# A change to a kernel

A Trainium2 kernel in raw Bass. Each change is traced through the code before it is run; then its result is given, and at the end why.

## The inputs

From the reference program:

~~~python
D_MODEL = 2048
BATCH = 1
SEQ = 256
DEPTH = 2
HEAD_DIM = 128
N_HEADS = D_MODEL // HEAD_DIM
MIX_WIDTH = N_HEADS * HEAD_DIM
N_SB_HEADS = N_HEADS // 2
N_FOX_HEADS = N_HEADS - N_SB_HEADS
SB_WIDTH = N_SB_HEADS * HEAD_DIM
FOX_WIDTH = N_FOX_HEADS * HEAD_DIM
P_IN = 3 * SB_WIDTH + 4 * FOX_WIDTH + N_FOX_HEADS
D_FF = (11 * D_MODEL) // 4
N_EXPERTS = 8
TOP_K = 2
D_FF_EXPERT = D_MODEL // 2
BLOCK_Q = 128
N_QUERY_CHUNKS = 8
NORM_EPS = 1e-6
kernel_name = "hybrid_stickbreak_fox_moe_trunk"
_drawn_inputs = setup_inputs
def setup_inputs(seed: int = 0) -> dict:
    key = jax.random.key(seed)
    ks = jax.random.split(key, 20)
    n_dense = (DEPTH + 1) // 2
    n_moe = DEPTH // 2
    nrm = jax.random.normal
    f32 = jnp.float32
    def gain(k, shape):
        return 1.0 + 0.02 * nrm(k, shape, f32)
    return {
        "x": nrm(ks[0], (BATCH, SEQ, D_MODEL), f32),
        "attn_norm": gain(ks[1], (DEPTH, D_MODEL)),
        "w_in": nrm(ks[2], (DEPTH, D_MODEL, P_IN), f32) * D_MODEL ** -0.5,
        "b_forget": 0.1 * nrm(ks[3], (DEPTH, N_FOX_HEADS), f32),
        "fox_q_norm": gain(ks[4], (DEPTH, HEAD_DIM)),
        "fox_k_norm": gain(ks[5], (DEPTH, HEAD_DIM)),
        "sb_out_norm": gain(ks[6], (DEPTH, SB_WIDTH)),
        "fox_out_norm": gain(ks[7], (DEPTH, FOX_WIDTH)),
        "w_out": nrm(ks[8], (DEPTH, MIX_WIDTH, D_MODEL), f32) * MIX_WIDTH ** -0.5,
        "ffn_norm": gain(ks[9], (DEPTH, D_MODEL)),
        "dense_w_gate": nrm(ks[10], (n_dense, D_MODEL, D_FF), f32) * D_MODEL ** -0.5,
        "dense_w_up": nrm(ks[11], (n_dense, D_MODEL, D_FF), f32) * D_MODEL ** -0.5,
        "dense_w_down": nrm(ks[12], (n_dense, D_FF, D_MODEL), f32) * D_FF ** -0.5,
        "router_w": nrm(ks[13], (n_moe, D_MODEL, N_EXPERTS), f32) * D_MODEL ** -0.5,
        "moe_w_gate": nrm(ks[14], (n_moe, N_EXPERTS, D_MODEL, D_FF_EXPERT), f32) * D_MODEL ** -0.5,
        "moe_w_up": nrm(ks[15], (n_moe, N_EXPERTS, D_MODEL, D_FF_EXPERT), f32) * D_MODEL ** -0.5,
        "moe_w_down": nrm(ks[16], (n_moe, N_EXPERTS, D_FF_EXPERT, D_MODEL), f32) * D_FF_EXPERT ** -0.5,
        "final_norm": gain(ks[17], (D_MODEL,)),
    }
def setup_inputs(seed=0):
    import zlib
    import numpy as np
    out = dict(_drawn_inputs(seed))
    spreads = {}
    factors = {'fox_q_norm': 7.249, 'fox_k_norm': 4.584, 'fox_out_norm': 2.913, 'final_norm': 2.826}
    for name, (base, spread) in spreads.items():
        noise = np.random.default_rng([zlib.crc32(name.encode()), seed]).standard_normal(out[name].shape)
        drawn = base * np.exp(spread * noise) if base else spread * noise
        out[name] = __import__('jax').numpy.asarray(drawn.astype(out[name].dtype))
    for name, factor in factors.items():
        out[name] = (out[name] * factor).astype(out[name].dtype)
    return out
~~~

## The kernel

This version passes the check below. Parts that the changes do not touch are left out, as marked.

~~~python
from contextlib import ExitStack
import concourse.bass as bass
from concourse import mybir
F32 = mybir.dt.float32
F32R = mybir.dt.float32r
U32 = mybir.dt.uint32
ALU = mybir.AluOpType
ACT = mybir.ActivationFunctionType
AX = mybir.AxisListType
P = 128
COLS = 512
BLOCKS = 2
UNIT_CHUNKS = 2
# ... lines 14 to 25 left out
    def up(self):
        self.n += 1
        return self.n if self.i is None else self.i * self.per + self.n
# ... lines 29 to 35 left out
def lin(const, per=0, i=None):
    return const if i is None else i * per + const
def trunk(nc, x, attn_norm, w_in, b_forget, fox_q_norm, fox_k_norm, sb_out_norm, fox_out_norm, w_out,
          ffn_norm, dense_w_gate, dense_w_up, dense_w_down, router_w, moe_w_gate, moe_w_up, moe_w_down,
          final_norm, out):
    D = x.shape[2]
    DEPTH = w_in.shape[0]
    CH = D // P
    HEADS = sb_out_norm.shape[1] // P
    W = sb_out_norm.shape[1]
    EXPERTS = router_w.shape[2]
# ... lines 47 to 49 left out
    NCOL = D // COLS
    GC = COLS // P
    JOB_UNITS = CH // UNIT_CHUNKS
# ... lines 53 to 61 left out
    OUT_FIRST, OUT_LAST = (0, JOB_UNITS - 2), (JOB_UNITS - 3, JOB_UNITS - 1)
# ... lines 63 to 73 left out
    GROUPS = [dense_w_gate.shape[2] // COLS, EXPERTS * F_EXP // COLS]
# ... lines 75 to 90 left out
    MAX_PASSES = EXPERTS + (2 * BLOCKS * P - EXPERTS) // P
    TABLE = 16
# ... lines 93 to 96 left out
    ATT_USES = (NJ + 2 * NCOL) // 2
    att_uses = [0, ATT_USES + 3 * GROUPS[0]]
    ffn_uses = [u + ATT_USES for u in att_uses]
# ... lines 100 to 108 left out
    with ExitStack() as ctx:
        def sb(name, shape, dt=F32):
            return ctx.enter_context(nc.sbuf_tensor(name, shape, dt))
        def sem(name):
            return ctx.enter_context(nc.semaphore(name))
        raw = sb("raw", [P, RAW_SLOTS, TILE_UNITS, UNIT_CHUNKS, COLS])
        w_hi = sb("w_hi", [P, SPLIT_SLOTS, UNIT_CHUNKS, COLS], F32R)
        w_lo = sb("w_lo", [P, SPLIT_SLOTS, UNIT_CHUNKS, COLS], F32R)
        h = sb("h", [P, BLOCKS, D])
        a_hi = sb("a_hi", [P, CH, BLOCKS * P], F32R)
        a_lo = sb("a_lo", [P, CH, BLOCKS * P], F32R)
        o_hi = sb("o_hi", [P, CH, BLOCKS * P], F32R)
        o_lo = sb("o_lo", [P, CH, BLOCKS * P], F32R)
        scr = sb("scr", [P, 4 * COLS])
# ... lines 123 to 127 left out
        nat = sb("nat", [P, 4, BLOCKS, COLS])
# ... lines 129 to 131 left out
        eg = sb("eg", [P, BLOCKS, COLS])
# ... lines 133 to 153 left out
        ss, rr, xx, tt = (sm[:, 2 * n:2 * n + 2] for n in range(4))
        hss, hr, hx, ht = (sm[:, 8 + 8 * n:16 + 8 * n] for n in range(4))
        sums = sm[:, 56:56 + BLOCKS * NCOL].rearrange("p (b c) -> p b c", b=BLOCKS)
# ... lines 157 to 160 left out
        rt_logits = eg[0:EXPERTS, 0, 0:BLOCKS * P]
# ... lines 162 to 179 left out
        home = sb("home", [P, 4], U32)
        hits = ob[:].rearrange("p a n -> p (a n)")[:, 0:TABLE * EXPERTS].rearrange("p (t e) -> p t e", t=TABLE)
        table_f = sb("table_f", [P, TABLE])
        table = sb("table", [P, TABLE + 1], mybir.dt.int32)
        flat = lambda t: t[:].rearrange("p c n -> p (c n)")
        x_hi, x_lo = (flat(t)[:, 0:D].rearrange("p (c n) -> p c n", c=CH) for t in (a_hi, a_lo))
# ... lines 186 to 202 stand in the diff
        loaded = [sem(f"loaded{s}") for s in range(RAW_SLOTS)]
        hi_ready = sem("hi_ready")
        lo_ready = sem("lo_ready")
        pool_ready = sem("pool_ready")
        used = sem("used")
        free = [sem(f"free{s}") for s in range(2)]
        x_in = [sem(f"x_in{c}") for c in range(NCOL)]
# ... lines 210 to 218 left out
        sq_cols = sem("sq_cols")
        ss_sum = sem("ss_sum")
        ss_ready = sem("ss_ready")
# ... lines 222 to 269 left out
        rt_max = sem("rt_max")
        rt_exp = sem("rt_exp")
        chosen = sem("chosen")
        ranks_ps = sem("ranks_ps")
        table_ready = sem("table_ready")
# ... lines 275 to 288 stand in the diff
        turned_lo = sem("turned_lo")
        slot_ready = sem("slot_ready")
        hT_ps = sem("hT_ps")
        hT_hi = sem("hT_hi")
        hT_ready = sem("hT_ready")
        act_own = sem("act_own")
        dve_own = sem("dve_own")
# ... lines 296 to 298 left out
        def low_ready(eng, u, per=0, i=None):
            if u >= M0:
                eng.wait_ge(lo_ready, lin(3 * M0 // 4 + u - M0 + 1, per, i))
            elif pools(u):
# ... lines 303 to 307 left out
        def h_ready(eng, n, c):
            if n == 0:
                eng.wait_ge(x_in[c], 16)
            elif n == 2:
                eng.wait_ge(free[1 - c % 2], att_uses[1] - 1 + c // 2)
            else:
                eng.wait_ge(free[c % 2], ffn_uses[n // 2] - 1 + c // 2)
# ... lines 315 to 317 left out
        def _(sp_):
            def load(tile, src, per=0, i=None):
                slot = tile % RAW_SLOTS
                if i is not None or tile >= RAW_SLOTS:
                    u = TILE_UNITS * (tile - RAW_SLOTS) + TILE_UNITS - 1
                    low_ready(sp_, u, TILE_UNITS * per, i)
                sp_.dma_start(raw[:, slot].rearrange("p u c n -> p (u c) n"),
                              src.rearrange("(c p) n -> p c n", p=P)).then_inc(loaded[slot], 16)
            def load_wide(tile, w, col, per=0, i=None):
                for t in range(CH // GC):
                    load(tile + t, w[t * COLS:(t + 1) * COLS, col], per, i)
            def load_x(c):
                sp_.dma_start(h[:, :, c * COLS:(c + 1) * COLS],
                              x[0, :, c * COLS:(c + 1) * COLS].rearrange("(b p) n -> p b n", p=P)).then_inc(x_in[c], 16)
            load_x(0)
            for layer in range(DEPTH):
                tile = layer_start[layer] // TILE_UNITS
                for j, (_, _, col) in enumerate(jobs):
                    if layer == 0 and j == 0:
                        load(0, w_in[0, 0:COLS, col:col + COLS])
                        load_x(1)
                        sp_.wait_ge(small_in, 16 * N_SMALL)
                        for t in range(1, CH // GC):
                            load(t, w_in[0, t * COLS:(t + 1) * COLS, col:col + COLS])
                            if t + 1 < NCOL:
                                load_x(t + 1)
                        for l in range(DEPTH):
                            sp_.dma_start(thin[:, l], w_in[l].rearrange("(c p) n -> p c n", p=P)[:, :, 3 * W + 4 * W:])\
                               .then_inc(thin_in, 16)
                        sp_.dma_start(thin[:, 2], router_w[0].rearrange("(c p) n -> p c n", p=P)).then_inc(thin_in, 16)
                        continue
                    if j == DECAY_OUT:
                        sp_.wait_ge(decay_ready, layer + 1)
                        sp_.dma_start(decay_dram[layer], ncT[:]).then_inc(decay_out, 16)
                    if j in BIAS_IN:
                        quad = BIAS_IN[j]
                        n = 2 * layer + quad - 2
                        sp_.wait_ge(decay_out, 16 * (layer + 1))
                        if n:
                            sp_.wait_ge(m_ready, 2 * n)
                        rows_ = decay_dram[layer:layer + 1, QUAD * (quad - 2):QUAD * (quad - 1), :]
                        sp_.dma_start(fx_bias[:, :, 0:P], rows_[:, :, 0:P].broadcast_to([P, QUAD, P])).then_inc(bias_in, 16)
                        sp_.dma_start(fx_bias[:, :, P:PW], rows_.broadcast_to([P, QUAD, BLOCKS * P])).then_inc(bias_in, 16)
                    load_wide(tile + j * CH // GC, w_in[layer], slice(col, col + COLS))
                for n, (c, u) in enumerate(out_units):
                    if layer == DEPTH - 1 and n == len(out_units) // 2:
                        sp_.wait_ge(qkT_ps, 4 * DEPTH)
                        sp_.dma_start(gain_row, ffn_norm[1:2, :].broadcast_to([P, D])).then_inc(row_in, 16)
                    if n % TILE_UNITS == 0:
                        r = u * UNIT_CHUNKS * P
                        load(tile + (PROJ_UNITS + n) // TILE_UNITS,
                             w_out[layer, r:r + COLS, c * COLS:(c + 1) * COLS])
                tile = ffn_start[layer] // TILE_UNITS
                per_group = GROUP_UNITS // TILE_UNITS
                if layer == 0:
                    wg, wu, wd = dense_w_gate[0], dense_w_up[0], dense_w_down[0]
                    load_wide(tile, wg, slice(0, COLS))
                    tile += CH // GC
                    with sp_.Fori(0, GROUPS[0] - 1) as i:
                        load_wide(tile, wu, bass.ts(i, COLS), per_group, i)
                        load_wide(tile + CH // GC, wg, bass.ds(i * COLS + COLS, COLS), per_group, i)
                        for c in range(NCOL):
                            load(tile + 2 * CH // GC + c, wd[bass.ts(i, COLS), c * COLS:(c + 1) * COLS],
                                 per_group, i)
                    tile += per_group * (GROUPS[0] - 1)
                    last = GROUPS[0] - 1
                    load_wide(tile, wu, slice(last * COLS, (last + 1) * COLS))
                    for c in range(NCOL):
                        load(tile + CH // GC + c, wd[last * COLS:(last + 1) * COLS, c * COLS:(c + 1) * COLS])
                else:
                    wg, wu, wd = moe_w_gate[0], moe_w_up[0], moe_w_down[0]
                    load_wide(tile, wg[0], slice(0, COLS))
                    tile += CH // GC
                    sp_.wait_ge(rows_out, 16 * NCOL)
                    for half, t in enumerate(fin):
                        sp_.dma_start(t, final_norm.rearrange("(a n) -> a n", a=1)[:, half * (D // 2):(half + 1) * (D // 2)]
                                      .broadcast_to([P, D // 2])).then_inc(fin_in, 16)
                    sp_.wait_ge(table_ready, 1)
                    passes = sp_.value_load(table[0:1, TABLE:TABLE + 1], min_val=EXPERTS, max_val=MAX_PASSES)
                    def after_gate(e, i):
                        t = tile
                        for half in range(HALVES):
                            col = slice(half * COLS, (half + 1) * COLS)
# ... lines 401 to 405 left out
                        for n, (c, k) in enumerate(down_units):
                            if n % TILE_UNITS == 0:
                                r = k * UNIT_CHUNKS * P
                                load(t, wd[e][r:r + COLS, c * COLS:(c + 1) * COLS], PASS_TILES, i)
                                t += 1
                        return t
                    with sp_.Fori(0, passes - 1) as i:
                        e = sp_.value_load(table[0:1, bass.ds(i, 1)], min_val=0, max_val=EXPERTS - 1)
                        t = after_gate(e, i)
                        e = sp_.value_load(table[0:1, bass.ds(i + 1, 1)], min_val=0, max_val=EXPERTS - 1)
                        load_wide(t, wg[e], slice(0, COLS), PASS_TILES, i)
                    t = after_gate(e, passes - 1)
                    for n in range((LEAD + TILE_UNITS - 1) // TILE_UNITS):
# ... lines 419 to 426 stand in the diff
                    sp_.dma_start(out[0, b * P:(b + 1) * P, half], h[:, b, half]).then_inc(stored, 16)
            sp_.wait_ge(stored, 16 * 2 * BLOCKS)
        @block.gpsimd
        def _(pool):
            pool.memset(ident[:], 0.0).then_inc(pool_own, 1)
# ... lines 432 to 448 left out
                pool.wait_ge(hi_ready, lin(u + 1, per, i))
                low_ready(pool, u - 1, per, i)
                nc.gpsimd.tensor_tensor(w_lo[:, u % SPLIT_SLOTS],
                                        raw[:, (u // TILE_UNITS) % RAW_SLOTS, u % TILE_UNITS],
                                        w_hi[:, u % SPLIT_SLOTS].bitcast(F32), ALU.subtract).then_inc(pool_ready, 1)
# ... lines 454 to 465 stand in the diff
                           allow_small_or_imprecise_dtypes=True).then_inc(pool_own, 1)
            for q in range(NCOL):
                pool.wait_ge(n_ready, q + 1)
                pool.dma_start(tokens_dram[:, q * COLS:(q + 1) * COLS].rearrange("(b p) n -> p b n", p=P), n_rows[q])\
                    .then_inc(rows_out, 16)
            def gather_rows(n, per=0, i=None):
                pool.wait_ge(slot_ready, lin(n + 1, per, i))
                if i is None:
                    pool.wait_ge(rows_out, 16 * NCOL)
                else:
                    pool.wait_ge(turned_ps, lin(4 * n, 4 * per, i))
# ... lines 477 to 517 stand in the diff
            own = Own()
            def split_hi(u, per=0, i=None):
                slot = u % SPLIT_SLOTS
                tile = u // TILE_UNITS
                if u % TILE_UNITS == 0:
                    act.wait_ge(loaded[tile % RAW_SLOTS],
# ... lines 524 to 528 left out
            def rsqrt_guess(y, s, n, scale, signal):
                nc.scalar.activation(y, s, ACT.Ln, bias=epsc[:, 0:1], scale=scale).then_inc(act_own, 1)
                act.wait_ge(act_own, own.up())
                nc.scalar.activation(y, y, ACT.Exp, scale=-0.5).then_inc(signal, 1)
# ... lines 533 to 541 left out
            def at_start(n, u):
# ... lines 543 to 547 left out
                if u == 2 and n:
                    norm_guess(n)
            squared = [0]
            def square_cols(n, c):
                h_ready(act, n, c)
                if squared[0]:
                    act.wait_ge(sq_cols, squared[0])
                squared[0] += 1
                for b in range(BLOCKS):
                    ins = nc.scalar.activation(eg[:, b], h[:, b, c * COLS:(c + 1) * COLS], ACT.Square,
                                               accum_out=sums[:, b, c:c + 1])
                ins.then_inc(sq_cols, 1)
            def norm_guess(n):
                act.wait_ge(ss_sum, n)
                rsqrt_guess(rr, ss, 2, 1.0 / D, ss_ready)
# ... lines 563 to 578 left out
            for layer in range(DEPTH):
# ... lines 580 to 587 left out
                for u in range(ATT_UNITS):
# ... lines 589 to 593 left out
                    j, last = u // JOB_UNITS, u % JOB_UNITS == JOB_UNITS - 1
                    if layer == 0 and u in SQUARE_FIRST:
# ... lines 596 to 599 left out
                        else:
                            act.wait_ge(act_own, own.n)
                        nc.scalar.activation(scr[:, 0:D], h[:, b, :], ACT.Square, accum_out=ss[:, b:b + 1])\
                          .then_inc(act_own, 1)
                        own.up()
                        if b == BLOCKS - 1:
                            act.wait_ge(act_own, own.n)
# ... lines 607 to 610 left out
                    if u == F_AT + 1:
                        act.wait_ge(f_x, L + 1)
                        nc.scalar.activation(fl, fz, ACT.Abs).then_inc(act_own, 1)
                        act.wait_ge(act_own, own.up())
                        nc.scalar.activation(fl, fl, ACT.Exp, scale=-1.0).then_inc(act_own, 1)
                        act.wait_ge(act_own, own.up())
                        nc.scalar.activation(fl, fl, ACT.Ln, bias=1.0).then_inc(f_ln, 1)
                    if j < NJ and last:
                        quad, what, _ = jobs[j]
                        pair = acc[:, j % 2]
                        use = att_uses[layer] + j // 2 + 1
                        if what == "q":
                            act.wait_ge(used, U0 + u + 1)
                            act.wait_ge(rr_ready, 2 * L + 1)
                            if quad == 3:
                                act.wait_ge(free[(j - 1) % 2], att_uses[layer] + (j - 1) // 2 + 1)
# ... lines 627 to 642 left out
                    for name, q, p in steps.get(u, ()):
# ... lines 644 to 649 left out
                        elif name == "scores" and not fx:
# ... lines 651 to 653 left out
                            nc.scalar.activation(t1, zp, ACT.Abs, scale=SCALE).then_inc(act_own, 1)
                            act.wait_ge(act_own, own.up())
                            nc.scalar.activation(t1, t1, ACT.Exp, scale=-1.0).then_inc(act_own, 1)
                            act.wait_ge(act_own, own.up())
                            nc.scalar.activation(t1, t1, ACT.Ln, bias=1.0).then_inc(z_ln, 1)
                        elif name == "scores":
                            act.wait_ge(m_ready, 4 * L + 2 * (q - 2) + p + 1)
                            for a in range(2):
                                for s, e, n in ((0, P, 0), (P, PW, 1)):
                                    ins = nc.scalar.activation(sp[:, a, s:e], zs[:, a, s:e], ACT.Exp,
                                                               bias=nm[:, 2 * a + n:2 * a + n + 1],
                                                               accum_out=lsum[:, 2 * n + a:2 * n + a + 1])
# ... lines 666 to 675 left out
                        elif name == "turn":
                            act.wait_ge(oT_ps, np_ + 1)
                            for a in range(2):
                                hd = 4 * q + 2 * p + a
                                g = head_gain(L, hd)
                                nc.scalar.activation(
                                    o_hi[:, hd, :].rearrange("p (b n) -> p b n", b=2),
# ... lines 683 to 686 left out
                F0, G0, A0, NG = ffn_start[layer], groups_before[layer], ffn_uses[layer], GROUPS[layer]
                def gate_exp(end, i=None):
                    if i is not None:
                        act.wait_ge(free[1], lin(A0 + 1, 3, i))
                    act.wait_ge(used, lin(end, GROUP_UNITS, i))
                    by_token(eg, acc[:, 0], ACT.Exp, nrr, g_exp)
                    by_token(silu, acc[:, 0], ACT.Copy, rr, free[0])
                def hidden_hi(n, per=0, i=None):
                    act.wait_ge(hT_ps, lin(G0 + n + 1, per, i))
                    nc.scalar.activation(o_hi[:, 0:GC].rearrange("p c n -> p (c n)"),
# ... lines 697 to 718 left out
            norm_guess(3)
# ... lines 720 to 728 left out
            passes = act.value_load(table[0:1, TABLE:TABLE + 1], min_val=EXPERTS, max_val=MAX_PASSES)
            with act.Fori(0, passes) as i:
                for u in range(PASS_UNITS):
                    split_hi(M0 + u + LEAD, PASS_UNITS, i)
                    if u < DOWN0 and u % (2 * UP_UNITS) == UP_UNITS - 1:
# ... lines 734 to 736 left out
                        act.wait_ge(free[0], lin(ffn_uses[1] - 2 + 3 * half, 4, i))
# ... lines 738 to 746 left out
                    if u in turn_at:
                        act.wait_ge(hT_ps, lin(GROUPS[0] + turn_at[u] + 1, HALVES, i))
                        nc.scalar.activation(hT_h[:, turn_at[u] * GC:turn_at[u] * GC + GC].rearrange("p c n -> p (c n)"),
                                             X[:, 0], ACT.Copy).then_inc(hT_hi, 1)
                    if u in down_end:
# ... lines 752 to 770 stand in the diff
            own = Own()
            def split_lo(u, per=0, i=None):
                if pools(u):
                    return
                slot = u % SPLIT_SLOTS
                dve.wait_ge(hi_ready, lin(u + 1, per, i))
                nc.vector.tensor_tensor(w_lo[:, slot], raw[:, (u // TILE_UNITS) % RAW_SLOTS, u % TILE_UNITS],
                                        w_hi[:, slot].bitcast(F32), ALU.subtract).then_inc(lo_ready, 1)
            def refine(y, s, x_, t_, scale, guessed, value):
                nc.vector.tensor_scalar(x_, s, scale, EPS, ALU.mult, ALU.add).then_inc(dve_own, 1)
# ... lines 781 to 786 left out
                nc.vector.tensor_scalar(t_, t_, -0.5, 1.5, ALU.mult, ALU.add).then_inc(dve_own, 1)
# ... lines 788 to 795 left out
                    nc.vector.scalar_tensor_tensor(
                        out=a_lo[:, k, :], in0=X[:, bank, (k % 2) * 256:(k % 2) * 256 + 256],
                        scalar=gain[:, g:g + 1], in1=a_hi[:, k, :].bitcast(F32), op0=ALU.mult,
                        op1=ALU.subtract).then_inc(a_ready, 1)
            def at_end(n, u):
# ... lines 801 to 809 stand in the diff
                refine(rr, ss, xx, tt, 1.0 / D, ss_ready, n + 1)
                for b in range(BLOCKS):
                    nc.vector.tensor_scalar(rr8[:, b], ones[:, 0:HEADS], rr[:, b:b + 1], None, ALU.mult)
                nc.vector.tensor_scalar(nrr, rr, -1.0, None, ALU.mult).then_inc(rr_ready, 1)
            def at_start(n, u):
# ... lines 815 to 820 left out
            def add_to_h(c, s, end):
                dve.wait_ge(used, end)
                nc.vector.tensor_tensor(h[:, :, c * COLS:(c + 1) * COLS], h[:, :, c * COLS:(c + 1) * COLS],
                                        acc[:, s], ALU.add).then_inc(free[s], 1)
            def gained(q):
                if q == 0:
                    dve.wait_ge(row_in, 16)
                dve.wait_ge(free[q % 2], ffn_uses[1] - 1 + q // 2)
                cols = slice(q * COLS, (q + 1) * COLS)
                nc.vector.tensor_tensor(n_rows[q], h[:, :, cols], gain_row[:, cols].rearrange("p (o n) -> p o n", o=1)
                                        .broadcast_to([P, BLOCKS, COLS]), ALU.mult).then_inc(n_ready, 1)
            for layer in range(DEPTH):
# ... lines 833 to 843 left out
                for u in range(ATT_UNITS):
# ... lines 845 to 847 left out
                    j, last = u // JOB_UNITS, u % JOB_UNITS == JOB_UNITS - 1
# ... lines 849 to 852 left out
                    if u == F_AT:
# ... lines 854 to 859 left out
                        nc.vector.tensor_scalar(fz, fl, bf[:, L:L + 1], None, ALU.add)
                        nc.vector.tensor_scalar(fm, fl, bf[:, L:L + 1], 0.0, ALU.add, ALU.min).then_inc(f_x, 1)
                    if u == F_AT + 2:
                        dve.wait_ge(f_ln, L + 1)
                        nc.vector.tensor_tensor_scan(fc, fm, fl, 0.0, ALU.add, ALU.subtract).then_inc(f_log, 1)
# ... lines 865 to 872 left out
                    if j < NJ and last:
                        quad, what, _ = jobs[j]
                        pair = acc[:, j % 2]
                        use = att_uses[layer] + j // 2 + 1
                        if what == "k":
# ... lines 878 to 880 left out
                            ins.then_inc(free[j % 2] if quad < 2 else k_done, 1)
                        if quad >= 2 and what in "qk":
                            dve.wait_ge(free[j % 2], use)
                            nc.vector.reduce_sum(kss, eg[:].rearrange("p b (h n) -> p (b h) n", n=P), AX.X)\
                              .then_inc(sq_sum, 1)
                        if what == "g":
                            dve.wait_ge(g_exp, gexp[L] + quad - 1)
                            nc.vector.tensor_scalar(g_nat, eg[:], 1.0, None, ALU.add).then_inc(free[j % 2], 1)
                    if 0 < j <= NJ and 0 <= u % JOB_UNITS - 2 < BLOCKS and jobs[j - 1][1] == "g":
                        dve.wait_ge(free[(j - 1) % 2], att_uses[layer] + (j - 1) // 2 + 1)
# ... lines 891 to 900 left out
                    for name, q, p in steps.get(u, ()):
# ... lines 902 to 919 left out
                        elif name == "scores" and not fx:
                            dve.wait_ge(z_scaled, 4 * L + 2 * q + p + 1)
                            dve.wait_ge(z_ln, 4 * L + 2 * q + p + 1)
                            nc.vector.scalar_tensor_tensor(out=sp[:], in0=zs, scalar=0.0, in1=t1, op0=ALU.max,
                                                           op1=ALU.add).then_inc(dve_own, 1)
# ... lines 925 to 954 left out
                        elif name == "values":
# ... lines 956 to 968 left out
                            nc.vector.reduce_sum(hss[:, 0:4], sq, AX.X).then_inc(o_sum, 1)
# ... lines 970 to 1000 left out
                def gate_silu(step, n, per=0, i=None):
                    if step == 0:
                        dve.wait_ge(g_exp, lin(gexp[L] + 2 + n + 1, per, i))
                        nc.vector.tensor_scalar(eg[:], eg[:], 1.0, None, ALU.add).then_inc(dve_own, 1)
# ... lines 1005 to 1007 left out
                    else:
                        dve.wait_ge(free[0], lin(A0 + max(3 * n - 1, 1), 3 * per, i))
# ... lines 1010 to 1012 left out
                def hidden(n, per=0, i=None):
# ... lines 1014 to 1018 left out
                    ins.then_inc(free[1], 1)
# ... lines 1020 to 1062 left out
            nc.vector.tensor_tensor(tt, rr, nrr, ALU.mult).then_inc(dve_own, 1)
            own.up()
            dve.wait_ge(rt_ps, 1)
            nc.vector.tensor_copy(rt_logits, acc[0:EXPERTS, 0, 0, 0:BLOCKS * P]).then_inc(rt_copied, 1)
# ... lines 1067 to 1088 left out
            nc.vector.tensor_tensor(both_e, first, second, ALU.add).then_inc(chosen, 1)
            dve.wait_ge(rt_exp, 1)
            nc.vector.tensor_tensor(gt1[:, :, 0:1], eq[:, :, 0:1], eq[:, :, 1:2], ALU.add).then_inc(dve_own, 1)
# ... lines 1092 to 1106 left out
            nc.vector.tensor_tensor_scan(last_pass, n_pass, off_e, 0.0, ALU.add, ALU.add).then_inc(dve_own, 1)
# ... lines 1108 to 1110 left out
            nc.vector.tensor_scalar(off_e, off_e, float(P), -1.0, ALU.mult, ALU.add).then_inc(dve_own, 1)
# ... lines 1112 to 1120 left out
            nc.vector.reduce_sum(pos[:, 2:4], second, AX.X).then_inc(dve_own, 1)
# ... lines 1122 to 1128 left out
            def next_slots(n, per=0, i=None):
                dve.wait_ge(pick_ready, lin(n + 1, per, i))
                nc.vector.tensor_scalar(pos, pos, -float(P), None, ALU.add).then_inc(dve_own, 1)
            def read_slots(n, per=0, i=None):
                dve.wait_ge(slots_ps, lin(n + 1, per, i))
                if i is not None:
                    dve.wait_ge(gathered, lin(16 * n, 16 * per, i))
                    dve.wait_ge(free[1], lin(ffn_uses[1] + HALVES, 4, i))
                nc.vector.tensor_copy(rt[:, 94:96], X[:, 1, 1:3])
                nc.vector.tensor_copy(slot_token[:], X[:, 1, 0:1]).then_inc(slot_ready, 1)
            def turned_low(n, per=0, i=None):
                dve.wait_ge(turned_hi, lin(n + 1, per, i))
                at = slice(n % 4 * 4, n % 4 * 4 + 4)
# ... lines 1142 to 1146 left out
            nc.vector.tensor_copy(home[:], pos).then_inc(dve_own, 1)
# ... lines 1148 to 1150 left out
            nc.vector.tensor_tensor(hits, last_pass.rearrange("p (o e) -> p o e", o=1).broadcast_to([P, TABLE, EXPERTS]),
                                    count[:, 0:TABLE].rearrange("p (t o) -> p t o", o=1)
                                    .broadcast_to([P, TABLE, EXPERTS]), ALU.is_le).then_inc(dve_own, 1)
            dve.wait_ge(dve_own, own.up())
            nc.vector.reduce_sum(table_f[:], hits, AX.X).then_inc(dve_own, 1)
            dve.wait_ge(dve_own, own.up())
            nc.vector.tensor_scalar(table[:, 0:TABLE], table_f[:], float(EXPERTS - 1), None, ALU.min)
            nc.vector.tensor_copy(table[:, TABLE:TABLE + 1], last_pass[:, EXPERTS - 1:EXPERTS]).then_inc(table_ready, 1)
# ... lines 1159 to 1162 left out
            passes = dve.value_load(table[0:1, TABLE:TABLE + 1], min_val=EXPERTS, max_val=MAX_PASSES)
            with dve.Fori(0, passes) as i:
                own.enter(i, OWN_DVE_PASS)
                for u in range(PASS_UNITS):
# ... lines 1167 to 1171 left out
                    if u < DOWN0 and step in (4, 5):
                        if step == 4:
                            dve.wait_ge(guess_ready, lin(half + 1, HALVES, i))
                            nc.vector.scalar_tensor_tensor(out=eg[:, 0], in0=eg[:, 0], scalar=1.0, in1=eg[:, 1],
                                                           op0=ALU.add, op1=ALU.mult).then_inc(dve_own, 1)
# ... lines 1177 to 1181 left out
                    if u < DOWN0 and step == 5:
                        dve.wait_ge(dve_own, own.now())
                        nc.vector.tensor_tensor(silu1, accs[:, 2 * half], eg[:, 0], ALU.mult).then_inc(free[0], 1)
                    if u < DOWN0 and u % (2 * UP_UNITS) == 2 * UP_UNITS - 1:
                        half = u // (2 * UP_UNITS)
                        dve.wait_ge(used, lin(M0 + u + 1, PASS_UNITS, i))
                        dve.wait_ge(free[0], lin(ffn_uses[1] + half + 1, 4, i))
                        dve.wait_ge(slot_ready, i + 1)
                        nc.vector.scalar_tensor_tensor(out=hid1, in0=accs[:, 2 * half + 1], scalar=slot_gate, in1=silu1,
                                                       op0=ALU.mult, op1=ALU.mult).then_inc(free[1], 1)
                    if u in turn_at:
                        dve.wait_ge(hT_hi, lin(GROUPS[0] + turn_at[u] + 1, HALVES, i))
                        at = slice(turn_at[u] * GC, turn_at[u] * GC + GC)
# ... lines 1195 to 1200 left out
                    if u == 2 * UP_UNITS + 5:
                        next_slots(1, 1, i)
                        own.up()
                    if u == slots_read:
                        read_slots(1, 1, i)
# ... lines 1206 to 1218 stand in the diff
                for half in (slice(0, D // 2), slice(D // 2, D)):
                    nc.vector.scalar_tensor_tensor(out=h[:, b, half], in0=h[:, b, half], scalar=rr[:, b:b + 1],
                                                   in1=fin[half.start // (D // 2)], op0=ALU.mult, op1=ALU.mult).then_inc(r_ready, 1)
        @block.tensor
        def _(pe):
            def products(lhs_hi, lhs_lo, k0, s, first, last, u, per=0, i=None):
                slot = u % SPLIT_SLOTS
                low_ready(pe, u, per, i)
                for c in range(UNIT_CHUNKS):
                    for b in range(BLOCKS):
# ... lines 1229 to 1233 left out
                        ins = nc.tensor.matmul(dst, lo, w_hi[:, slot, c], start=False,
                                               stop=last and c == UNIT_CHUNKS - 1)
# ... lines 1236 to 1263 left out
            for layer in range(DEPTH):
                L = layer
                U0 = layer_start[layer]
                for u in range(ATT_UNITS):
                    if u < PROJ_UNITS:
                        j, ju = u // JOB_UNITS, u % JOB_UNITS
                        s, use = j % 2, att_uses[layer] + j // 2
                        if ju == 0 and use > 0:
                            pe.wait_ge(free[s], use)
# ... lines 1273 to 1276 left out
                        first, last, lhs, k0 = ju == 0, ju == JOB_UNITS - 1, (a_hi, a_lo), UNIT_CHUNKS * ju
                    else:
                        c, ju = out_units[u - PROJ_UNITS]
                        s, use = c % 2, att_uses[layer] + NJ // 2 + c // 2 + NCOL // 2 * (ju >= OUT_FIRST[1])
                        if ju in OUT_FIRST:
                            pe.wait_ge(free[s], use)
                        if c == 0:
                            pe.wait_ge(oT_ready, 8 * L + ju + 1)
                        first, last, lhs, k0 = ju in OUT_FIRST, ju in OUT_LAST, (o_hi, o_lo), UNIT_CHUNKS * ju
                    ins = products(*lhs, k0, s, first, last, U0 + u)
# ... lines 1287 to 1305 left out
                    for name, q, p in steps.get(u, ()):
                        nq, np_ = 4 * L + q, 8 * L + 2 * q + p
                        fx = q >= 2
                        if name == "qk":
# ... lines 1310 to 1312 left out
                            else:
                                jq = 3 * q
                                pe.wait_ge(free[jq % 2], att_uses[layer] + jq // 2 + 1)
                                pe.wait_ge(free[(jq + 1) % 2], att_uses[layer] + (jq + 1) // 2 + 1)
# ... lines 1317 to 1359 left out
                        elif name == "values":
                            pe.wait_ge(w_ready, np_ + 1)
                            jv = max(j for j in range(NJ) if jobs[j][0] == q and jobs[j][1] == "v")
                            pe.wait_ge(free[jv % 2], att_uses[layer] + jv // 2 + 1)
# ... lines 1364 to 1379 left out
                def input_job(s, use, u0, uses_per=0, per=0, i=None, after=None, fresh=None):
                    pe.wait_ge(free[s], lin(use, uses_per, i))
# ... lines 1382 to 1390 left out
                def turn_hidden(n, per=0, i=None):
                    pe.wait_ge(free[1], lin(A0 + 3 * n + 1, 3 * per, i))
# ... lines 1393 to 1399 left out
                def down_jobs(n, gate_between, u0, per=0, i=None, fresh=None):
                    pe.wait_ge(hT_ready, lin(G0 + n + 1, per, i))
                    for c in range(NCOL):
                        s = 1 - c % 2
                        use = A0 + 3 * n + c // 2 + 1 + (1 if s == 0 and gate_between else 0)
                        pe.wait_ge(free[s], lin(use, 3 * per, i))
# ... lines 1406 to 1425 left out
            pe.wait_ge(free[0], ffn_uses[1])
# ... lines 1427 to 1473 left out
            passes = pe.value_load(table[0:1, TABLE:TABLE + 1], min_val=EXPERTS, max_val=MAX_PASSES)
            with pe.Fori(0, passes) as i:
                for u in range(PASS_UNITS):
                    if u < DOWN0:
                        job, ju = u // UP_UNITS, u % UP_UNITS
                        s = job
                        if ju == 0:
                            pe.wait_ge(free[s % 2], lin(ffn_uses[1] - 1 + job // 2, 4, i))
# ... lines 1482 to 1484 left out
                    else:
                        c, k = down_units[u - DOWN0]
                        s = c
                        if k == 0:
                            pe.wait_ge(free[s % 2], lin(ffn_uses[1] + 1 + c // 2, 4, i))
# ... lines 1490 to 1494 left out
                    if u in turn_at:
                        pe.wait_ge(free[1], lin(ffn_uses[1] + turn_at[u] + 1, 4, i))
# ... lines 1497 to 1520 left out
~~~

## The check

Each version is built for the chip and then run in the instruction-level simulator with its race detector on. The run must end, and the outputs must be finite and agree with the reference within bounds. A version can fail by a data race, a semaphore race, a deadlock, NaN or inf, wrong values, a read of memory that it has not written, or a refusal by the build. The simulator fills memory that was never written with NaN and refuses most reads of bytes that still belong to an earlier tile. The race detector takes semaphore waits and drains, with what follows from them, as order. Queue order serves between TensorE's matmuls and transposes, except in the row-tile case below; on another engine it does not order a compute instruction's write after an earlier compute instruction's read, whatever the distance. It also counts as data races, when nothing orders them, two engines on one PSUM bank and 32-partition quadrant, reads included; two matmuls from different row tiles of one tiling mode into one bank and quadrant; and two Pool instructions in which different Q7 cores both read or both write the same 16 partitions, the cores being counted from each operand's start partition. A wait on an engine's compute instruction covers its earlier compute instructions. Most reads of SBUF or PSUM bytes last written under another tensor's name are refused, padding included.

## Change 1, to the kernel above

~~~diff
--- before.py
+++ after.py
@@ -186,17 +186,14 @@
         hT_h, hT_l = (flat(t)[:, D:D + F_EXP].rearrange("p (c n) -> p c n", n=P) for t in (a_hi, a_lo))
         y_out = nat[:, 0:2].rearrange("p a b n -> p (a b n)")
         x_rows = scr
-        back = [flat(t).bitcast(F32).rearrange("p (b j n) -> p b j n", b=BLOCKS, j=2) for t in (o_hi, o_lo)]
-        back = [back[0], back[1][:, :, :, 0:COLS], back[1][:, :, :, COLS:2 * COLS]]
+        back = [flat(t).bitcast(F32).rearrange("p (j n) -> p j n", j=2) for t in (o_hi, o_lo)]
         fin = [t[:].rearrange("p h n -> p (h n)") for t in (qT, kT)]
         gain_row = nat[:, 0:2].rearrange("p a b n -> p (a b n)")
         n_rows = [nat[:, 2], nat[:, 3]] + [t.rearrange("p (b n) -> p b n", b=BLOCKS) for t in fin]
         ncT = sb("ncT", [HEADS, BLOCKS * P])
         decay_dram = nc.dram_tensor("decay_dram", [DEPTH, HEADS, BLOCKS * P], F32)
         tokens_dram = nc.dram_tensor("tokens_dram", [BLOCKS * P, D], F32)
-        Y_COLS = (slice(0, 2 * COLS), slice(2 * COLS, 3 * COLS), slice(3 * COLS, D))
-        slots_dram = [nc.dram_tensor(f"slots_dram{n}", [MAX_PASSES * P, c.stop - c.start], F32)
-                      for n, c in enumerate(Y_COLS)]
+        slots_dram = nc.dram_tensor("slots_dram", [MAX_PASSES * P, D], F32)
         acc = ctx.enter_context(nc.psum_tensor("acc", [P, 2, BLOCKS, COLS], F32))
         X = ctx.enter_context(nc.psum_tensor("X", [P, 4, COLS], F32))
         accs = acc[:].rearrange("p a b n -> p (a b) n")
@@ -275,14 +272,13 @@
         row_in = sem("row_in")
         n_ready = sem("n_ready")
         rows_out = sem("rows_out")
-        last_out = sem("last_out")
         spare_in = sem("spare_in")
         transfer_may = sem("transfer_may")
         pick_ready = sem("pick_ready")
         gates_ready = sem("gates_ready")
         slots_ps = sem("slots_ps")
         gathered = sem("gathered")
-        returned = [sem(f"returned{n}") for n in range(3)]
+        returned = [[sem(f"returned{b}_{j}") for j in range(2)] for b in range(BLOCKS)]
         h_added = sem("h_added")
         turned_ps = sem("turned_ps")
         turned_hi = sem("turned_hi")
@@ -419,8 +415,6 @@
                         low_ready(sp_, TILE_UNITS * (t + n - RAW_SLOTS) + TILE_UNITS - 1, PASS_UNITS, passes - 1)
                         sp_.dma_start(raw[:, (t + n) % RAW_SLOTS, 0, 0, 0:8], wd[0][0:P, 0:8])\
                            .then_inc(loaded[(t + n) % RAW_SLOTS], 16)
-            sp_.wait_ge(free[1], passes * 4 + ffn_uses[1])
-            sp_.dma_start(slots_dram[2][bass.ds((passes - 1) * P, P), :], y_out[:, 3 * COLS:D]).then_inc(last_out, 16)
             for b in range(BLOCKS):
                 for n, half in enumerate((slice(0, D // 2), slice(D // 2, D))):
                     sp_.wait_ge(r_ready, 1 + 2 * b + n)
@@ -454,12 +448,10 @@
             with pool.Fori(0, M0 // 8) as i:
                 low_parts(POOL_UNIT, 8, i)
                 low_parts(4 + POOL_UNIT, 8, i)
-            for n, cols in enumerate(Y_COLS):
-                spare = slice(EXPERTS * P, MAX_PASSES * P)
-                pool.dma_start(slots_dram[n][spare, :], moe_w_down[0, 0][0:(MAX_PASSES - EXPERTS) * P, cols])\
-                    .then_inc(spare_in, 16)
+            spare = slice(EXPERTS * P, MAX_PASSES * P)
+            pool.dma_start(slots_dram[spare, :], moe_w_down[0, 0][0:(MAX_PASSES - EXPERTS) * P, :]).then_inc(spare_in, 16)
             pool.wait_ge(w_ready, 8 * DEPTH)
-            pool.wait_ge(spare_in, 48)
+            pool.wait_ge(spare_in, 16)
             nc.gpsimd.iota(count, pattern=[[1, P]], base=0, channel_multiplier=0,
                            allow_small_or_imprecise_dtypes=True).then_inc(pool_own, 1)
             nc.gpsimd.iota(token, pattern=[[P, BLOCKS]], base=0, channel_multiplier=1,
@@ -477,41 +469,27 @@
                     pool.sem_inc(transfer_may, 1)
                 pool.indirect_dma_start(x_rows[:], None, tokens_dram[:], bass.IndirectOffsetOnAxis(slot_token[:, 0:1], 0))\
                     .then_inc(gathered, 16)
-            def y_done(jobs_, i):
+            def store_y(i):
                 for s in range(2):
-                    pool.wait_ge(free[s], lin(ffn_uses[1] + jobs_[s], 4, i))
+                    pool.wait_ge(free[s], lin(ffn_uses[1] + 4, 4, i))
                 pool.sem_inc(transfer_may, 1)
-            def store_y(n, i, done):
-                pool.dma_start(slots_dram[n][bass.ds(i * P, P), :], y_out[:, Y_COLS[n]]).then_inc(done, 16)
+                pool.dma_start(slots_dram[bass.ds(i * P, P), :], y_out).then_inc(rows_out, 16)
             gather_rows(0)
             pool.wait_ge(table_ready, 1)
             passes = pool.value_load(table[0:1, TABLE:TABLE + 1], min_val=EXPERTS, max_val=MAX_PASSES)
             with pool.Fori(0, passes - 1) as i:
                 gather_rows(1, 1, i)
-                y_done((3, 3), i)
-                store_y(0, i, rows_out)
-                y_done((4, 3), i)
-                store_y(1, i, rows_out)
-                y_done((4, 4), i)
-                store_y(2, i, rows_out)
+                store_y(i)
             last = passes - 1
-            def return_rows(n):
-                for b in range(BLOCKS):
-                    for j in range(2):
-                        pool.indirect_dma_start(back[n][:, b, j], None, slots_dram[n][:],
-                                                bass.IndirectOffsetOnAxis(home[:, 2 * j + b:2 * j + b + 1], 0))\
-                            .then_inc(returned[n], 16)
             gather_rows(1, 1, last)
-            y_done((3, 3), last)
-            store_y(0, last, rows_out)
-            y_done((4, 3), last)
-            store_y(1, last, rows_out)
-            pool.wait_ge(rows_out, last * 48 + 16 * (NCOL + 2))
+            store_y(last)
+            pool.wait_ge(rows_out, last * 16 + 16 * (NCOL + 1))
             pool.sem_inc(transfer_may, 1)
-            return_rows(0)
-            return_rows(1)
-            pool.wait_ge(last_out, 16)
-            return_rows(2)
+            for b in range(BLOCKS):
+                for j in range(2):
+                    pool.indirect_dma_start(back[b][:, j], None, slots_dram[:],
+                                            bass.IndirectOffsetOnAxis(home[:, 2 * j + b:2 * j + b + 1], 0))\
+                        .then_inc(returned[b][j], 16)
         N_CONSTS = 7
         @block.scalar
         def _(act):
@@ -752,19 +730,21 @@
                         c = down_end[u]
                         act.wait_ge(used, lin(M0 + u + 1, PASS_UNITS, i))
                         if c == 0:
-                            act.wait_ge(rows_out, lin(16 * NCOL, 48, i))
+                            act.wait_ge(rows_out, lin(16 * NCOL, 16, i))
                         nc.scalar.activation(y_out[:, c * COLS:(c + 1) * COLS], accs[:, c], ACT.Copy)\
                           .then_inc(free[c % 2], 1)
                     if u in turn_x_at:
                         turned_high(4 + turn_x_at[u], 4, i)
-            for n, cols in enumerate(Y_COLS):
-                act.wait_ge(h_added, n + 1)
-                if n:
-                    act.wait_ge(sq_cols, NCOL * 3 + n)
-                for b in range(BLOCKS):
-                    junk = X[:, 2 * b:2 * b + 2].rearrange("p a n -> p (a n)")[:, 0:cols.stop - cols.start]
-                    ins = nc.scalar.activation(junk, h[:, b, cols], ACT.Square, accum_out=sums[:, b, n:n + 1])
-                ins.then_inc(sq_cols, 1)
+            for b in range(BLOCKS):
+                act.wait_ge(h_added, b + 1)
+                if b:
+                    act.wait_ge(act_own, own.n)
+                ins = nc.scalar.activation(X[:].rearrange("p a n -> p (a n)"), h[:, b, :], ACT.Square,
+                                           accum_out=ss[:, b:b + 1])
+                if b == 0:
+                    ins.then_inc(act_own, 1)
+                    own.up()
+            ins.then_inc(sq_cols, 1)
             norm_guess(4)
         @block.vector
         def _(dve):
@@ -801,9 +781,11 @@
                 if u in SPLIT_AT_END:
                     input_lo(n, SPLIT_AT_END[u])
             def one_over_rms(n):
-                if n:
-                    dve.wait_ge(sq_cols, NCOL * n if n < 4 else NCOL * 3 + len(Y_COLS))
-                    nc.vector.reduce_sum(ss, sums if n < 4 else sums[:, :, 0:3], AX.X).then_inc(ss_sum, 1)
+                if n == 4:
+                    dve.wait_ge(sq_cols, NCOL * 3 + 1)
+                elif n:
+                    dve.wait_ge(sq_cols, NCOL * n)
+                    nc.vector.reduce_sum(ss, sums, AX.X).then_inc(ss_sum, 1)
                     dve.wait_ge(ss_sum, n)
                 else:
                     dve.wait_ge(ss_ready, 1)
@@ -1206,13 +1188,13 @@
                     if u in turn_x_at:
                         turned_low(4 + turn_x_at[u], 4, i)
                 own.leave(passes)
-            for n, cols in enumerate(Y_COLS):
-                dve.wait_ge(returned[n], 64)
+            for b in range(BLOCKS):
                 for j in range(2):
+                    dve.wait_ge(returned[b][j], 16)
                     if j:
                         dve.wait_ge(dve_own, own.up())
-                    ins = nc.vector.tensor_tensor(h[:, :, cols], h[:, :, cols], back[n][:, :, j], ALU.add)
-                    ins.then_inc(dve_own if j == 0 else h_added, 1)
+                    nc.vector.tensor_tensor(h[:, b, :], h[:, b, :], back[b][:, j], ALU.add)\
+                      .then_inc(dve_own if j == 0 else h_added, 1)
             one_over_rms(4)
             dve.wait_ge(fin_in, 32)
             for b in range(BLOCKS):
~~~

### Trace

1. Inventory of the hunks.
 - `back` becomes two views, one per block, over `o_hi` and `o_lo`, each `[P, 2, D]`.
 - `Y_COLS` goes. `slots_dram` becomes one DRAM tensor of `[MAX_PASSES * P, D]`.
 - `last_out` goes. `returned` becomes four semaphores, indexed by block and `j`.
 - SP loses its wait on `free[1]` and the last store of `y_out[:, 3 * COLS:D]`.
 - Pool fills the spare rows with one DMA and waits `spare_in` for 16.
 - Pool stores `y_out` once a pass on `rows_out`. After the last pass it waits for that and issues four indirect DMAs.
 - ScalarE waits `rows_out` at `lin(16 * NCOL, 16, i)`. Its final squares run per block into all four banks of `X`, with `ss[:, b:b+1]` as the accumulator, and signal `act_own` and one `sq_cols`.
 - `one_over_rms(4)` waits `sq_cols` at `NCOL * 3 + 1` and no longer does a `reduce_sum` into `ss`.
 - VectorE adds the returned rows per block on `dve_own` and `h_added`.

2. Views. `o_hi` is `[P, CH, BLOCKS * P]` = 16 * 256 = 4096 words, and `(j n)` with j=2 gives n=2048 = D. `back[b][:, j]` is `[P, 2048]`, the same shape as `h[:, b, :]` and as one row of `slots_dram`. The old `back` covered the same two tensors, so no new buffer is claimed.

3. Spare rows. `MAX_PASSES` = 8 + (512 - 8)//128 = 11. The DMA fills rows 1024 to 1407, which is 384 rows of 2048, from `moe_w_down[0, 0]` with 1024 rows. It is in bounds. One DMA of 16 matches `pool.wait_ge(spare_in, 16)`, which comes before every store, so the spare write is ordered ahead of any store into those rows.

4. `rows_out`. The four token DMAs bring it to 64. In pass 0 ScalarE waits 64 before c == 0, in pass 1 it waits 80, and in the last pass 64 + 16*(passes-1). The store of pass i adds 16, so the wait in pass i+1 is met exactly when the store of pass i has landed. Could two stores share the count? The store of pass i+1 follows `free[s]` at its last drains, and those follow the ScalarE wait at c == 0 of that pass. Only one store is in flight.

5. Is all of `y_out` written when it is stored? ScalarE drains c = 0, 2 onto `free[0]` and c = 1, 3 onto `free[1]`. With the two uses per semaphore from gate, up and hidden work, each counts 4 a pass. `store_y` waits `ffn_uses[1] + 4 + 4i` on both, so all four columns are in. The final pool wait is `last * 16 + 16 * 5` = 64 + 16*passes, the full count after `passes` stores. The gathers therefore read landed rows, and the removed SP store has no wait left on `last_out`.

6. Gathers and adds. Each of the four indirect DMAs has its own semaphore, and VectorE waits 16 on each before reading `back[b][:, j]`. The j=1 add waits `dve_own` for the j=0 add. `h_added` becomes 1 for b=0 and 2 for b=1, as ScalarE's `act.wait_ge(h_added, b + 1)` asks. VectorE's adds touch block 1 while ScalarE reads block 0, which are disjoint bytes.

7. Final squares. The output is 2048 fp32 words, four banks of `X`, and the Trainium skill's ScalarE page (activation LUTs) gives a PSUM free limit of 4K. The second writer of `X` waits `act_own` for the first. `sq_cols` goes from 12 to 13 on the block 1 square, which matches `NCOL * 3 + 1`. The earlier square is covered by the same engine's later increment, so VectorE may read `ss`.

8. The removed block took an increment with it. The old branch for n = 4 had `reduce_sum(...).then_inc(ss_sum, 1)`; the new `if n == 4:` branch has only the wait on `sq_cols`. Who still waits on `ss_sum`? ScalarE runs `norm_guess(4)`, a context line after the squares, and its body is `act.wait_ge(ss_sum, n)`, which the diff leaves alone.

9. Count of `ss_sum`. Calls with n = 0 take the `else` branch without it. n = 1 gives 1, n = 2 gives 2, n = 3 gives 3. VectorE's own `dve.wait_ge(ss_sum, n)` straight after each increment agrees with exactly one per norm. `one_over_rms(4)` adds none, so the value stays at 3. Could an unprinted line add one? None is printed.

10. Result of that count. ScalarE stands at `ss_sum` >= 4 with 3 and never issues the `Ln` and `Exp` whose signal is `ss_ready`. VectorE, in `refine(rr, ss, xx, tt, 1.0 / D, ss_ready, n + 1)`, needs `ss_ready` at 5, and it has 4 from norms 0 to 3. `r_ready` is then never raised, SP waits on it before the `out` stores, and `stored` never fills.

11. Remaining places. `transfer_may` is only incremented in the printed lines; any waiter is left out. `own.n` at b = 1 follows an `own.up()` just above it, in the same counter that `rsqrt_guess` uses next.

12. Weighing. The store, gather and add paths close by their counts. The missing fourth `ss_sum` increment stops ScalarE on every schedule, after all passes and before any output. No race was found ahead of it. The forecast is a hang in the final norm.

Verdict before the run: it deadlocks (chance of passing: 3 in 100).

### Result

The version deadlocked.

~~~text
DeadlockException: Deadlock detected!
simulate(): machine quiescent with 8 timeline(s) still parked — deadlock:
  The program has branches, so an instruction said to be still to come may never run.
  Core 0: ACT is stuck at I-2852 (Activation, kernel.py:508): ss_sum (Sem124) is 3 and must be >= 4. Everything found on this core that adds to it has run; DVE I-4488 (TensorReduce, kernel.py:788) is the last in program order.
  Core 0: DVE is stuck at I-4912 (TensorTensor, kernel.py:763): ss_ready (Sem125) is 4 and must be >= 5. ACT I-2854 (Activation, kernel.py:510) would add 1, but comes 1 instruction after I-2852, where ACT is stuck.
  Core 0: PE is stuck at I-10958 (EventSemaphore): barrier_Pool_Activation_PE_DVE_SP_release (Sem97) is 0 and must be >= 1. PL I-10965 (EventSemaphore) would add 4, but comes 1 instruction after I-10964, where PL is stuck.
  Core 0: SP is stuck at I-857 (DMACopy, kernel.py:421): r_ready (Sem126) is 0 and must be >= 1. DVE I-4932 (TensorScalarPtr, kernel.py:1202) would add 1, but comes 11 instructions after I-4912, where DVE is stuck; 3 more instructions would add to it.
  Core 0: PL is stuck at I-10964 (EventSemaphore, just after kernel.py:490): barrier_Pool_Activation_PE_DVE_SP_gather (Sem96) is 1 and must be >= 4. SP I-10961 (Drain, just after kernel.py:421) would add 1, but comes 5 instructions after I-857, where SP is stuck; 2 more instructions would add to it.
~~~

## Trying a fix

Steps 8 to 10 found this: the message's ACT, stuck at `ss_sum` 3 of 4, is `norm_guess(4)`; DVE at `ss_ready` 4 of 5 and SP at `r_ready` 0 follow. ScalarE must instead wait for its own squares of `ss`, at `sq_cols` 13.

~~~diff
--- before.py
+++ after.py
@@ -746,5 +746,6 @@
                     own.up()
             ins.then_inc(sq_cols, 1)
-            norm_guess(4)
+            act.wait_ge(sq_cols, NCOL * 3 + 1)
+            rsqrt_guess(rr, ss, 2, 1.0 / D, ss_ready)
         @block.vector
         def _(dve):
~~~

The block 1 square raises `sq_cols` from 12 to 13, and the wait covers both accumulators, so `Ln` reads finished sums and `ss_ready` reaches 5. Losing the VectorE increment also loses an order on `rr`, but the waits on `h_added` already put VectorE's earlier readers first. The simulator passed every store of `y_out` and every gather without stopping. A race in the final norm or a fault in left-out lines remains the small risk. Chance of passing: 88 in 100.

The patched version passed the check.

The run confirms that the final norm completes and that no second fault was hidden behind the hang; it does not cover a chip, where the patched version was not run. The patch cures the fault. It keeps the direct accumulation into `ss` and the dropped `reduce_sum`, and adds only the wait that `Ln` needs on ScalarE's own squares. `ss_sum` still serves norms 1 to 3, and the printed lines show no other place to mend.

## Why change 1 failed

The rule comes from the code: a wait for a count needs increments that reach it, so an instruction that leaves takes its increment from every wait on that semaphore whose count needs it. Before the change, the `if n:` branch of `one_over_rms` also ran the `reduce_sum` for n = 4 and so met the wait in `norm_guess(4)`. A chip would be harmed too, since no printed line supplies the fourth increment there either; not run.

The trace in hindsight. Step 8 decided it, by asking who still waits on the semaphore whose increment left with the `reduce_sum`. Steps 9 and 10 hold, and the message bears out their counts. Recounted: `MAX_PASSES` 11, 384 spare rows, `rows_out` 64 + 16 * passes, `sq_cols` 13. Step 9 left open whether an unprinted line adds to `ss_sum`; the message settles it, as everything found that adds to it has run. Step 11 rested on left-out lines for `transfer_may`; the patched version keeps those increments. The patched version, which keeps the new stores, gathers and adds, supports steps 2 to 7 in the simulator only.

To carry over. When a change removes an instruction that raises a semaphore, list every wait on that semaphore, on every engine and inside helpers the diff leaves alone, and recount it for each call or pass in which the increment is gone.
